# A change to a kernel

A Trainium2 kernel in Tile. Each change is traced through the code before it is run; then its result is given, and at the end why.

## The inputs

From the reference program:

~~~python
D_MODEL = 1024
BATCH = 1
SEQ = 1024
DEPTH = 2
DEC_BATCH = 8
DEC_SEQ = 16
PAST_LEN = 128
CHUNK = 64
N_LAYERS_A = DEPTH // 2
N_LAYERS_B = DEPTH - N_LAYERS_A
HEAD_DIM = 64
N_HEADS = D_MODEL // HEAD_DIM
N_KV_HEADS = 4
GROUP = N_HEADS // N_KV_HEADS
WINDOW_A = 128
LEFT_CHUNKS_A = WINDOW_A // CHUNK
LEFT_CHUNKS_B = 8
WINDOW_B = LEFT_CHUNKS_B * CHUNK
MAX_REL = 128
N_REL = 2 * MAX_REL + 1
D_FF = 4 * D_MODEL
EPS = 1e-6
NEG = -1e30
kernel_name = "yoco_chunk_stream_encoder_step"
_drawn_inputs = setup_inputs
def setup_inputs(seed: int = 0) -> dict:
    key = jax.random.key(seed)
    ks = jax.random.split(key, 24)
    nrm = lambda k, shape, scale: jax.random.normal(k, shape, jnp.float32) * scale
    len_a = min(WINDOW_A, PAST_LEN)
    len_b = min(WINDOW_B, PAST_LEN)
    qkv_w = (N_HEADS + 2 * N_KV_HEADS) * HEAD_DIM
    return {
        "x_prompt": nrm(ks[0], (BATCH, SEQ, D_MODEL), 1.0),
        "x_sample": nrm(ks[1], (DEC_BATCH, DEC_SEQ, D_MODEL), 1.0),
        "cache_k_a": nrm(ks[2], (N_LAYERS_A, DEC_BATCH, len_a, N_KV_HEADS, HEAD_DIM), 1.0),
        "cache_v_a": nrm(ks[3], (N_LAYERS_A, DEC_BATCH, len_a, N_KV_HEADS, HEAD_DIM), 1.0),
        "cache_k_b": nrm(ks[4], (DEC_BATCH, len_b, N_KV_HEADS, HEAD_DIM), 1.0),
        "cache_v_b": nrm(ks[5], (DEC_BATCH, len_b, N_KV_HEADS, HEAD_DIM), 1.0),
        "g_attn": 1.0 + nrm(ks[6], (DEPTH, D_MODEL), 0.05),
        "g_mlp": 1.0 + nrm(ks[7], (DEPTH, D_MODEL), 0.05),
        "w_qkv_a": nrm(ks[8], (N_LAYERS_A, D_MODEL, qkv_w), D_MODEL ** -0.5),
        "g_q_a": 1.0 + nrm(ks[9], (N_LAYERS_A, HEAD_DIM), 0.05),
        "g_k_a": 1.0 + nrm(ks[10], (N_LAYERS_A, HEAD_DIM), 0.05),
        "sink_a": nrm(ks[11], (N_LAYERS_A, N_HEADS), 0.5),
        "w_o_a": nrm(ks[12], (N_LAYERS_A, N_HEADS * HEAD_DIM, D_MODEL), (N_HEADS * HEAD_DIM) ** -0.5),
        "g_kv": 1.0 + nrm(ks[13], (D_MODEL,), 0.05),
        "w_kv": nrm(ks[14], (D_MODEL, 2 * N_KV_HEADS * HEAD_DIM), D_MODEL ** -0.5),
        "g_k_b": 1.0 + nrm(ks[15], (HEAD_DIM,), 0.05),
        "w_q_b": nrm(ks[16], (N_LAYERS_B, D_MODEL, N_HEADS * HEAD_DIM), D_MODEL ** -0.5),
        "g_q_b": 1.0 + nrm(ks[17], (N_LAYERS_B, HEAD_DIM), 0.05),
        "rel_bias_b": nrm(ks[18], (N_LAYERS_B, N_HEADS, N_REL), 0.5),
        "w_o_b": nrm(ks[19], (N_LAYERS_B, N_HEADS * HEAD_DIM, D_MODEL), (N_HEADS * HEAD_DIM) ** -0.5),
        "w_up": nrm(ks[20], (DEPTH, D_MODEL, D_FF), D_MODEL ** -0.5),
        "w_down": nrm(ks[21], (DEPTH, D_FF, D_MODEL), D_FF ** -0.5),
    }
def setup_inputs(seed=0):
    import zlib
    import numpy as np
    out = dict(_drawn_inputs(seed))
    spreads = {}
    factors = {'g_q_a': 4.268, 'g_q_b': 8.0, 'sink_a': 7.199}
    for name, (base, spread) in spreads.items():
        noise = np.random.default_rng([zlib.crc32(name.encode()), seed]).standard_normal(out[name].shape)
        drawn = base * np.exp(spread * noise) if base else spread * noise
        out[name] = __import__('jax').numpy.asarray(drawn.astype(out[name].dtype))
    for name, factor in factors.items():
        out[name] = (out[name] * factor).astype(out[name].dtype)
    return out
~~~

## The kernel

This version passes the check below. Parts that the changes do not touch are left out, as marked.

~~~python
from contextlib import ExitStack, nullcontext
import numpy as np
import concourse.bass as bass
import concourse.tile as tile
from concourse import mybir
F32 = mybir.dt.float32
F32R = mybir.dt.float32r
AF = mybir.ActivationFunctionType
ALU = mybir.AluOpType
AX = mybir.AxisListType
PE = mybir.EngineType.PE
P = 128
D = 1024
KC = D // P
NT = 8
ST = NT
NTILE = NT + 1
H = 16
KV = 4
G = 4
HD = 64
FF = 4096
FB = 256
# ... lines 24 to 29 stand in the diff
NREL = 257
SLOPES = [float(np.float32(2.0) ** np.float32(-8.0 * h / H)) for h in range(1, H + 1)]
C_BA = 0
C_SA = 256
C_SL2 = 544
C_SLS = 560
C_OH = 564
C_W = 568
def shape_constants():
    c = np.zeros((P, C_W), np.float32)
    q = np.arange(P)[:, None]
    k = np.arange(2 * P)[None, :]
    ba = np.abs(q + P - k).astype(np.float32)
    ba[:64, 192:256] = BIG
    ba[64:, 0:64] = BIG
    c[:, C_BA : C_BA + 256] = ba
    sa = np.full((P, 288), BIG, np.float32)
    i = np.arange(16)
    for hh in range(4):
        for b in range(2):
            r = slice(b * 64 + hh * 16, b * 64 + hh * 16 + 16)
            sa[r, b * P : (b + 1) * P] = P + i[:, None] - np.arange(P)[None, :]
            sa[r, 256 + b * 16 : 256 + b * 16 + 16] = np.abs(i[:, None] - i[None, :])
    c[:, C_SA : C_SA + 288] = sa
    s = np.array(SLOPES, np.float32)
    c[:, C_SL2 : C_SL2 + H] = s * s / HD
    c[:, C_SLS : C_SLS + KV] = s.reshape(KV, G).T[np.arange(P) % 64 // 16]
    c[:, C_OH : C_OH + G] = np.arange(P)[:, None] % 64 // 16 == np.arange(G)
    return c
def halves(t):
    return [t[:, 0:4], t[:, 4:8]]
class Build:
    def __init__(self, tc, ins, outs):
        self.tc = tc
        self.nc = tc.nc
        self.ins = ins
        self.outs = outs
    def psum(self, role, shape, name):
        pool, tag = self.roles[role]
        return pool.tile(shape, F32, tag=tag, name=name)
    def psum_pools(self, st, name, banks, roles):
        pools = {}
        for tag, (bufs, _) in banks.items():
            pools[tag] = st.enter_context(
                self.tc.tile_pool(
                    name=f"ps_{name}_{tag}", bufs=bufs, space=bass.MemoryType.PSUM,
                    reuse_waits="tile",
                )
            )
        self.roles = {r: (pools[t], t) for r, t in roles.items()}
    def pool(self, st, name, bufs=1, side=None):
        return st.enter_context(
            self.tc.tile_pool(name=name, bufs=bufs, side=side, reuse_waits="tile")
        )
    def pad(self, st, name, n, side=None):
        self.pool(st, name, side=side).tile([P, n], F32, tag="pad", name="pad")
    def split(self, hi, lo, src, hi_eng="act", lo_eng="dve"):
        nc = self.nc
        if hi_eng == "act":
            a = nc.scalar.copy(hi, src)
        elif hi_eng == "pool":
            a = nc.gpsimd.tensor_copy(hi, src)
        else:
            a = nc.vector.tensor_copy(hi, src)
        e = nc.vector if lo_eng == "dve" else nc.gpsimd
        return a, e.tensor_tensor(lo, src, hi.bitcast(F32), ALU.subtract)
    def raw(self, shape):
        self.nraw += 1
        pool, tag = self.raws[self.nraw % len(self.raws)]
        return pool.tile(shape, F32, tag=tag, name=tag, bufs=2)
    def load_block(self, dst, w, n0, g, ks=range(0, KC, 2), first=False):
        nc = self.nc
        wr = w.rearrange("(k p) n -> p k n", p=P)
        for k0 in ks:
            raw = self.raw([P, 2, 512])
            step = 1 if first else 2
            for k in range(0, 2, step):
                self.gate = nc.sync.dma_start(
                    raw[:, k : k + step], wr[:, k0 + k : k0 + k + step, n0 : n0 + 512]
                )
# ... lines 110 to 158 left out
    def q_stage1(self, work, small, ps, t, nb, fold):
# ... lines 160 to 162 left out
        qr = work.tile([P, 8, HD], F32, tag="qr", name="qr", bufs=self.qrb)
# ... lines 164 to 178 left out
    def q_stage2(self, qpool, qr, t):
        pt = self.transpose_pairs(qr, 4)
        qT = qpool.tile([P, 2, G, P], F32R, tag="qT", name="qT", bufs=2)
# ... lines 182 to 197 left out
    def stack(self, src, even, odd):
        a, b = slice(0, 64), slice(64, 128)
# ... lines 200 to 235 left out
    def k_transpose(self, ks, dst):
        a, b = slice(0, 64), slice(64, 128)
# ... lines 238 to 261 left out
    def load_halves(self, layer, half, t, a, b, e=None):
# ... lines 263 to 269 left out
    def pv_store(self, apool, pv, dst, j):
        nc = self.nc
        t = apool.tile([P, 512], F32, tag="pvt", name="pvt", bufs=2)
# ... lines 273 to 278 left out
    def pv_out(self, apool, pv, oT, j):
        nc = self.nc
        t = apool.tile([64, 2, 2, P], F32, tag="pvt", name="pvt", bufs=1)
# ... lines 282 to 290 left out
    def score_a(self, apool, small, t, j, qT, probs):
# ... lines 292 to 297 left out
        p = apool.tile([P, G, 256], F32, tag="p", name="p", bufs=self.pb)
# ... lines 299 to 335 left out
    def score_b(self, apool, small, t, j, qT, probs):
# ... lines 337 to 350 left out
        for i2 in range(0, G, 2):
# ... lines 352 to 355 left out
            elif far:
                sf = [self.psum("s", [P, 384], "ps_sf") for _ in range(2)]
# ... lines 358 to 376 left out
            for i in range(2):
                h = i2 + i
                p = apool.tile([P, 640], F32, tag="p", name="p", bufs=self.pb)
# ... lines 380 to 388 left out
                ps.append(p)
            h2 = slice(i2, i2 + 2)
# ... lines 391 to 399 left out
    def score_w(self, apool, small, t, j, qT, probs):
# ... lines 401 to 408 left out
        for i2 in range(0, G, 2):
            sl = [self.psum("s", [P, 512], "ps_s")[:, 0:W] for _ in range(2)]
# ... lines 411 to 427 left out
            for i in range(2):
                h = i2 + i
                p = apool.tile([P, 640], F32, tag="p", name="p", bufs=self.pb)
# ... lines 431 to 434 left out
                ps.append(p)
            h2 = slice(i2, i2 + 2)
# ... lines 437 to 448 left out
    def unit(self, up, small, layer, bp, j, v8, gq8, cache_k, cache_v):
# ... lines 450 to 473 left out
        if "p" in self.engs:
            yield
            a, b = slice(0, 64), slice(64, 128)
# ... lines 477 to 512 left out
        for b in range(2):
            r = slice(b * 64, b * 64 + 64)
# ... lines 515 to 527 left out
        for b in range(2):
            c = slice(b * 64, b * 64 + 64)
# ... lines 530 to 561 left out
    def wo_phase(self, layer, sx, x8, wo):
        nc = self.nc
        with ExitStack() as st:
# ... lines 565 to 568 left out
            lo, hi = slice(0, 512), slice(512, 1024)
            def O(t, z):
# ... lines 571 to 575 left out
                else:
                    xs[t] = work.tile([P, D], F32, tag="x", name="x", bufs=3)
# ... lines 578 to 592 left out
            def M(t):
                x = xs[t]
                for n in range(2) if t not in self.wo_done else ():
                    nn = slice(n * 512, n * 512 + 512)
# ... lines 597 to 612 left out
                tt(s[0], x2[:, lo], x2[:, hi], ALU.add)
                tt(s[1], s[0], x1[:, lo], ALU.subtract)
                tt(s[2], x1[:, lo], x2[:, lo], ALU.subtract)
                tt(s[3], x1[:, hi], s[1], ALU.subtract)
                return [x1[:, lo], x1[:, hi], x2[:, hi], *s]
            def T(i, src):
                c = slice(i * P, i * P + P)
                for p in (0, 1, 2, 3, 4, 5, 6):
                    turn(src[p], sx[p], c, slice(0, 4))
            order = WO_ORDER[layer]
            ready, pend = set(), []
            z = 0
            for t in order[:2]:
                O(t, z % 2)
                z += t not in self.wo_done
            for n, t in enumerate(order):
                if n + 2 < NTILE:
                    O(order[n + 2], z % 2)
                    z += order[n + 2] not in self.wo_done
                M(t)
                ready.add(t)
                for f in pend:
                    f()
                pend = []
                if t == ST:
                    def sample():
                        for h in range(2):
                            turn(xs[ST][:, h * 512 : h * 512 + 512], x8, slice(0, P), slice(4 * h, 4 * h + 4))
                    pend.append(sample)
                elif (t + 4) % NT in ready:
                    i = t % 4
                    T(i, S(i))
            for f in pend:
                f()
    def combos(self, a11, a12, a21, a22, s):
        tt = self.nc.vector.tensor_tensor
        tt(s[0], a21, a22, ALU.add)
        tt(s[1], s[0], a11, ALU.subtract)
        tt(s[3], a12, s[1], ALU.subtract)
        tt(s[2], a11, a21, ALU.subtract)
    def mm3(self, ps, ah, al, bh, bl, first, last):
        mm = self.nc.tensor.matmul
        a = mm(ps, ah, bh, start=first, stop=False, skip_group_check=True)
        mm(ps, ah, bl, start=False, stop=False, skip_group_check=True)
        return a, mm(ps, al, bh, start=False, stop=last, skip_group_check=True)
    def behind(self, a, b):
        self.tc.add_manual_dep(b.ins, a.ins.name, AFTER, reason="order")
    def follow(self, a, b):
        if self.pe is not None:
            self.behind(self.pe, a)
        self.pe = b
    def up_pools(self, st, layer):
        sx = [None] * 8
        for p in (6, 2, 3, 5, 7, 4, 1, 0):
            pool = self.pool(st, f"h{p}_{layer}", side="right")
            shape = [P, KC, P] if p == 7 else [P, 4, NT // 2 * P]
            sx[p] = [pool.tile(shape, F32R, tag=f"sx{v}", name="sx") for v in range(2)]
        qp = self.pool(st, f"uq{layer}", side="right")
        rp = self.pool(st, f"ur{layer}", side="right")
        return sx[:7], sx[7], (qp, rp)
    def up_raw(self, layer, pools, b):
        rp = pools[1]
        wu = self.ins["w_up"][layer].rearrange("(h k p) n -> h p k n", h=2, p=P)
        raw = []
        for h in range(2):
            r = rp.tile([P, 4, FB], F32, tag="r", name="ru", bufs=3)
            self.nc.sync.dma_start(r, wu[h, :, :, b * FB : (b + 1) * FB])
            raw.append(r)
        return raw
    def mlp_up(self, layer, sx, x8, rp, raw0):
        nc = self.nc
        tt = nc.vector.tensor_tensor
        with ExitStack() as st:
            self.psum_pools(
                st, f"up{layer}", dict(x=(2, 1), z=(2, 1), y=(2, 1), s=(1, 1), t=(1, 1)),
                dict(x="x", y="y", z="z", s="s", t="t"),
            )
            groups = [[f"t0{n}" for n in (1, 2, 0, 3)] + ["q00", "q01"], ["t11", "t12"], ["t10", "t13"], ["q10", "q11"]]
            home = {}
            for n, tags in enumerate(groups):
                wp = self.pool(st, f"uw{n}_{layer}")
                home.update((t, wp) for t in tags)
            hp = self.pool(st, f"uh{layer}")
            def weights(b):
                raw = self.up_raw(layer, rp, b) if b else raw0
                quad = []
                for h in range(2):
                    q = [
                        take(f"q{b % 2}{v}") if h else rp[0].tile([P, 4, FB], F32R, tag=f"q{v}", name="wq")
                        for v in range(2)
                    ]
                    self.split(q[0], q[1], raw[h])
                    quad.append(q)
                b11, b12 = raw[0][:, :, 0:P], raw[0][:, :, P:FB]
                b21, b22 = raw[1][:, :, 0:P], raw[1][:, :, P:FB]
                t = b11, b22, b12, b21
                tt(t[0], b12, b11, ALU.subtract)
                tt(t[2], b22, b12, ALU.subtract)
                tt(t[1], b22, t[0], ALU.subtract)
                tt(t[3], b21, t[1], ALU.subtract)
                ts = [None] * 4
                for n in (1, 2, 0, 3):
                    w = take(f"t{b % 2}{n}")
                    self.split(w[:, 0], w[:, 1], t[n])
                    ts[n] = w[:, 0], w[:, 1]
                q = lambda h, n: [quad[h][v][:, :, n * P : n * P + P] for v in range(2)]
                return quad, [q(0, 0), q(1, 0), q(1, 1), ts[3], ts[0], ts[1], ts[2]]
            def act(t, src):
                a = nc.scalar.activation(t, src, AF.Relu)
                nc.scalar.activation(t, t, AF.Square)
                return a
            def sample(quad):
                s8 = self.psum("s", [P, FB], "ps_s8")
                z = []
                for h in range(2):
                    for k in range(4):
                        kk = h * 4 + k
                        z.append(self.mm3(
                            s8, x8[0][:, kk], x8[1][:, kk], quad[h][0][:, k], quad[h][1][:, k],
                            kk == 0, kk == KC - 1,
                        ))
                self.follow(z[0][0], z[-1][1])
                h8 = hp.tile([P, FB], F32, tag="h8", name="h8")
                self.marks = [act(h8, s8)]
                return h8
            def turn(b, h8):
                t8 = self.psum("t", [P, 2, P], "ps_t8")
                for h in range(2):
                    nc.tensor.transpose(t8[:, h], h8[:, h * P : h * P + P], self.ident)
                h8t = hp.tile([P, 2, 2, P], F32R, tag="h8t", name="h8t")
                self.split(h8t[:, 0], h8t[:, 1], t8)
                nc.gpsimd.dma_start(self.h8d[b], h8t.bitcast(F32))
            def tokens(blk, quad, ws, e, c, with_sample):
                w = c.stop - c.start
                v = [z[:, c] for z in e]
                def product(ps, p, first, last):
                    (wh, wl), (sh, sl) = ws[p], sx[SIDE[p]]
                    z = [
                        self.mm3(
                            ps, wh[:, k], wl[:, k], sh[:, k, c], sl[:, k, c],
                            first and k == 0, last and k == 3,
                        )
                        for k in range(4)
                    ]
                    self.follow(z[0][0], z[-1][1])
                X = self.psum("x", [P, 512], "ps_x")[:, 0:w]
                Y = self.psum("y", [P, 512], "ps_y")[:, 0:w]
                Z = self.psum("z", [P, 512], "ps_z")[:, 0:w]
                product(X, 0, True, True)
                nc.scalar.copy(v[0], X)
                product(Z, 1, True, True)
                tt(v[0], Z, v[0], ALU.add)
                act(v[0], v[0])
                product(X, 5, False, True)
                nc.scalar.copy(v[1], X)
                if with_sample:
                    h8 = sample(quad)
                product(X, 6, False, True)
                a = nc.scalar.copy(v[3], X)
                product(Y, 4, True, True)
                b = tt(v[3], Y, v[3], ALU.add)
                if with_sample:
                    self.marks += [a, b]
                act(v[3], v[3])
                product(X, 3, False, True)
                act(v[2], X)
                if with_sample:
                    turn(blk, h8)
                product(Y, 2, False, True)
                tt(v[1], Y, v[1], ALU.add)
                act(v[1], v[1])
            def wtile(tag):
                return home[tag].tile([P, 4, FB] if tag[0] == "q" else [P, 2, 4, P], F32R, tag=tag, name="w")
# ... lines 786 to 803 stand in the diff
        wd = self.ins["w_down"][layer].rearrange("(b h p) n -> h p b n", h=2, p=P)
        with ExitStack() as st:
            self.psum_pools(st, f"dn{layer}", dict(y=(4, 1), x=(4, 1)), dict(x="x", y="y"))
            kinds = dict(
                s=([P, 2, 4, 512], F32R), w=([P, 2, 4, 512], F32R), h=([P, 4, 2, 2, P], F32R),
                r=([P, 4, 512], F32), p=([P, 4, D], F32),
            )
            homes = {}
            def fresh(tag):
                shape, dt = kinds[tag[0]]
                return homes[tag].tile(shape, dt, tag=tag, name=tag)
            slots = {}
            def place(name, *tags, side=None):
                pool = self.pool(st, f"d{name}{layer}", side=side)
                for t in tags:
                    homes[t] = pool
                    slots[t] = fresh(t)
            def take(tag):
                return slots.pop(tag) if tag in slots else fresh(tag)
            for n, tags in enumerate((("p0",), ("w2",), ("s2",), ("r5", "r6"), ("h8",), ("s1",), ("w1",), ("s0",))):
                place(f"e{n}_", *tags, side="right")
            place("a", "w0", "r1")
            place("b", "r2")
            place("c", "r3")
            place("d", "r4")
            xp = self.pool(st, f"dx{layer}")
            xs = {}
            for t in range(NT // 2, NT):
                xs[t] = xp.tile([P, D], F32, tag=f"x{t}", name="x")
            self.bias_tiles(xp)
            xp.tile([P, 504], F32, tag="pad", name="pad")
            place("g", "r0")
            yp = self.pool(st, f"dy{layer}")
            for t in (ST, 0, 1):
                xs[t] = yp.tile([P, D], F32, tag=f"x{t}", name="x")
            yp = self.pool(st, f"dz{layer}")
            for t in (2, 3):
                xs[t] = yp.tile([P, D], F32, tag=f"x{t}", name="x")
            self.pe = self.sp = None
            self.nr = 0
            def take_raw():
                self.nr += 1
                return take(f"r{RORDER[(self.nr - 1) % 7]}")
            N = [slice(0, 512), slice(512, 1024)]
            ns = NFB // 4
            count = 0
            for s in range(ns):
                b = [[None, None], [None, None]]
                svs = {}
                def load(dst, src):
                    a = nc.sync.dma_start(dst, src)
                    if s == 0:
                        if self.sp is not None:
                            self.behind(self.sp, a)
                        self.sp = a
                def load_b(h, n):
                    r = take_raw()
                    load(r, wd[h, :, s * 4 : s * 4 + 4, N[n]])
                    b[h][n] = r
                def load_s(p):
                    nonlocal count
                    z = take(f"s{count % 3}")
                    svs[p] = z, f"w{(count + (count >= 9) + (count >= 16)) % 3}"
                    count += 1
                    load(z[:, 1].bitcast(F32), self.hd[s][:, p])
                def wsplit(p, src):
                    w = take(svs[p][1])
                    self.cut = self.split(w[:, 0], w[:, 1], src)
                    return w[:, 0], w[:, 1]
                def ssplit(p):
                    z = svs[p][0]
                    self.cut = self.split(z[:, 0], z[:, 1], z[:, 1].bitcast(F32))
                    return z[:, 0], z[:, 1]
                def load_x(*ts):
                    for t in ts if s == 0 else ():
                        load(xs[t], self.xd[t])
                if layer == 0 and s == 1:
                    self.prep_bias(self.dp)
                def load_h():
                    h8 = take("h8")
# ... lines 884 to 903 left out
                def product(banks, w, sv, first, done):
                    for i in range(4):
                        c = slice(i * P, i * P + P)
# ... lines 907 to 930 left out
                X = [bank("x") for _ in range(4)]
# ... lines 932 to 948 left out
                Z = [bank("y") for _ in range(4)]
# ... lines 950 to 963 left out
                Y = [bank("y") for _ in range(4)]
# ... lines 965 to 996 left out
    def prep_bias(self, dp):
        nc = self.nc
        with ExitStack() as st:
# ... lines 1000 to 1010 left out
            def fsrc(h, off, n, nh, hs, w):
                return bass.AP(
                    tensor=ra.tensor, offset=ra.offset + h * P * 384 + 127 + off,
                    ap=[[383, n], [hs * P * 384, nh], [1, w]],
# ... lines 1015 to 1017 left out
            for h4 in range(G):
                for b in range(2):
                    r = slice(b * 64 + h4 * 16, b * 64 + h4 * 16 + 16)
# ... lines 1021 to 1025 left out
    def load_gains(self, pool):
        nc, I = self.nc, self.ins
        g = pool.tile([5 * KC, P], F32, tag="pvt", name="g", bufs=1)
# ... lines 1029 to 1047 left out
    def run(self):
        nc, tc = self.nc, self.tc
        I = self.ins
# ... lines 1051 to 1057 left out
        with ExitStack() as top:
            cp = self.pool(top, "const")
            self.pad(top, "edge", 104, "right")
            dp = top.enter_context(tc.tile_pool(name="dram", bufs=1, space=bass.MemoryType.DRAM))
# ... lines 1062 to 1078 left out
            self.oTd = [
                [
                    [dram([P, 2 if t < NT and CFG[l]["o2"] else 1, 4, P], f"oTd{l}_{b}_{t}")
# ... lines 1082 to 1088 left out
            self.hd = [dram([P, 7, 4, 512], f"hd{n}") for n in range(NFB // 4)]
            self.h8d = [dram([P, 2, 2, P], f"h8d{n}") for n in range(NFB)]
            self.qT8d = [[dram([P, 512], f"qT8d{l}_{j}") for j in range(KV)] for l in range(2)]
# ... lines 1092 to 1101 left out
            for layer in range(2):
                with ExitStack() as st:
# ... lines 1104 to 1114 left out
                    with ExitStack() as more:
                        self.wa.append(self.pool(more, f"wb{layer}"))
                        wo = self.attention(layer)
                    sx, x8, rp = self.up_pools(st, layer)
                    raw0 = self.up_raw(layer, rp, 0)
                    self.wo_phase(layer, sx, x8, wo)
                    low.close()
                    self.mlp_up(layer, sx, x8, rp, raw0)
                self.mlp_down(layer, y if layer else lambda t: self.xd[t])
    def sinks(self, ring):
        nc, I = self.nc, self.ins
# ... lines 1126 to 1140 left out
    def attention(self, layer):
        nc, I = self.nc, self.ins
# ... lines 1143 to 1158 left out
        with ExitStack() as st:
# ... lines 1160 to 1171 left out
            self.scratch = lambda s, d, n: work.tile(s, d, tag="scr", name=n, bufs=2)
# ... lines 1173 to 1185 left out
            def X(t):
                if A and t == ST:
                    xr[t] = apool.tile([P, D], F32, tag="qT", name="x", bufs=2)
                elif A:
                    xr[t] = work.tile([P, D], F32, tag="x", name="x", bufs=2)
                elif t == ST:
                    nb = cfg["bias_bufs"]
                    x = ring.tile([P, G, 256], F32, tag="biasB", name="x", bufs=nb)
# ... lines 1194 to 1197 left out
            def N(t, at="h"):
# ... lines 1199 to 1203 left out
                elif at == "p" and A:
                    hh = apool.tile([P, 2, 4, P], F32R, tag="p", name="hh", bufs=cfg["p_bufs"])
                    hl = apool.tile([P, 2, 4, P], F32R, tag="p", name="hl", bufs=cfg["p_bufs"])
                    hh, hl = ([z[:, 0], z[:, 1]] for z in (hh, hl))
                elif at == "pt":
                    hh = [apool.tile([P, 4, P], F32R, tag="pth", name="hh") for _ in range(2)]
                    hl = [apool.tile([P, 4, P], F32R, tag="ptl", name="hl") for _ in range(2)]
                else:
                    n = cfg["p_bufs"]
                    hh = [apool.tile([P, 4, P], F32R, tag="p", name="hh", bufs=n) for _ in range(2)]
                    hl = [apool.tile([P, 4, P], F32R, tag="p", name="hl", bufs=n) for _ in range(2)]
# ... lines 1215 to 1220 left out
            def spill(t):
                for z in range(2):
                    c = slice(4 * z, 4 * z + 4)
# ... lines 1224 to 1234 left out
            def chunks(t, w, done, role):
                ps = []
                def chunk(k):
                    if k == 0:
                        ps.append(self.psum(role, [P, 512], "ps_mm"))
# ... lines 1240 to 1256 left out
            def Q1(t, nb, role="m"):
                def done(ps):
                    qss[t] = self.q_stage1(work, small, ps, t, nb, A)
                return chunks(t, lambda: wq[nb], done, role)
# ... lines 1261 to 1296 left out
            def V(g, fills=()):
# ... lines 1298 to 1306 left out
                for i, (get, *r) in enumerate(l):
                    if not cfg["sf"]:
                        pend.append((self.p_split(apool, get), *r))
                    for _ in range(-(-ns * i // n), -(-ns * (i + 1) // n)):
                        next(scores, None)
                    if cfg["sf"]:
                        pend.append((self.p_split(apool, get), *r))
# ... lines 1314 to 1329 left out
            def WO(t, half):
# ... lines 1331 to 1336 left out
                elif kind == 1:
                    oh = work.tile([P, 4, P], F32R, tag="qr", name="oh", bufs=self.qrb)
                    ol = work.tile([P, 4, P], F32R, tag="qr", name="ol", bufs=self.qrb)
# ... lines 1340 to 1344 left out
                if home == "x":
                    xt = work.tile([P, D], F32, tag="x", name="xo", bufs=2)
# ... lines 1347 to 1354 left out
                def chunk(i):
# ... lines 1356 to 1359 left out
                    nn = slice(n * 512, n * 512 + 512)
# ... lines 1361 to 1366 left out
            def bias_b(j):
                b = ring.tile([P, G, 256], F32, tag="biasB", name="biasB", bufs=cfg["bias_bufs"])
# ... lines 1369 to 1375 left out
            wq = {}
# ... lines 1377 to 1416 left out
            if 1 not in psp:
                wq[0] = self.wslot()
                self.load_block(wq[0], wq_src, 0, gq)
# ... lines 1420 to 1436 left out
            if 1 in psp:
                wq[0] = self.wslot()
                for k0 in range(0, KC, 2):
                    self.load_split(wq[0], 1, [k0, k0 + 1])
# ... lines 1441 to 1458 left out
            for _ in range(cfg["la"] - 2):
# ... lines 1460 to 1488 left out
            def load(n, i):
                if n == 0:
                    if i == 0:
                        wq[1] = self.wslot()
                    if 2 not in psp:
                        self.load_block(wq[1], wq_src, 512, gq, [2 * i])
                    else:
                        self.load_split(wq[1], 2, [2 * i, 2 * i + 1])
# ... lines 1497 to 1544 left out
            for _ in u_prev:
# ... lines 1546 to 1610 left out
def kernel(**inputs):
# ... lines 1612 to 1624 left out
    for i, (shape, dtype) in enumerate(_OUTS):
        dt = mybir.dt.from_np(np.dtype(dtype))
        outs.append(nc.dram_tensor(f"out_{i}", shape, dt, kind="ExternalOutput").ap())
# ... lines 1628 to 1631 left out
~~~

## The check

Each version is built for the chip and then run in the instruction-level simulator with its race detector on. The run must end, and the outputs must be finite and agree with the reference within bounds. A version can fail by a data race, a semaphore race, a deadlock, NaN or inf, wrong values, a read of memory that it has not written, or a refusal by the build. The simulator fills memory that was never written with NaN and refuses most reads of bytes that still belong to an earlier tile. Tile gives a tile its slot at its first write; tiles of one tag take their slots in the order in which the code first writes them, while other ready work may be reordered; a deadlock over slots is found when the kernel is built.

## Change 1, to the kernel above

~~~diff
--- before.py
+++ after.py
@@ -24,6 +24,7 @@
 NFB = FF // FB
 SIDE = (0, 1, 6, 2, 3, 4, 5)
 HB = 11
+EARLY_BLOCKS = 2
 RORDER = (0, 1, 5, 2, 3, 6, 4)
 EPS = 1e-6
 BIG = 1e30
@@ -786,18 +787,28 @@
             new = {t: wtile(t) for tags in groups for t in tags}
             take = lambda tag: new.pop(tag) if tag in new else wtile(tag)
             self.pe = None
-            for b in range(NFB):
-                quad, ws = weights(b)
-                e = [hp.tile([P, 512], F32, tag="h", name="hc", bufs=HB) for _ in range(4)]
-                if b == 0:
-                    tokens(b, quad, ws, e, slice(0, 256), False)
-                    tokens(b, quad, ws, e, slice(256, 512), True)
-                else:
-                    tokens(b, quad, ws, e, slice(0, 512), True)
-                s = [hp.tile([P, 512], F32, tag="h", name="hs", bufs=HB) for _ in range(3)]
+            halves = [slice(0, 256), slice(256, 512)]
+            def htile(name):
+                return hp.tile([P, 512], F32, tag="h", name=name, bufs=HB)
+            def finish(b, e):
+                s = [htile("hs") for _ in range(3)]
                 self.combos(*e, [s[0], s[1], e[2], s[2]])
                 for p, z in enumerate((e[0], e[1], e[3], s[0], s[1], e[2], s[2])):
                     nc.gpsimd.dma_start(self.hd[b // 4][:, p, b % 4], z)
+            begun = []
+            for b in range(EARLY_BLOCKS):
+                quad, ws = weights(b)
+                e = [htile("hc") for _ in range(4)]
+                tokens(b, quad, ws, e, halves[0], False)
+                begun.append((b, quad, ws, e))
+            for b, quad, ws, e in begun:
+                tokens(b, quad, ws, e, halves[1], True)
+                finish(b, e)
+            for b in range(EARLY_BLOCKS, NFB):
+                quad, ws = weights(b)
+                e = [htile("hc") for _ in range(4)]
+                tokens(b, quad, ws, e, slice(0, 512), True)
+                finish(b, e)
     def mlp_down(self, layer, out):
         nc = self.nc
         tt = nc.vector.tensor_tensor
~~~

### Trace

1. The diff, hunk by hunk.
 - Hunk 1 adds the constant `EARLY_BLOCKS = 2`. No memory is touched.
 - Hunk 2 rewrites the block loop of `mlp_up`. It adds a local `halves` list and the helpers `htile` (tag `h`, `bufs=HB`) and `finish` (the combos and the seven stores to `self.hd`).
 - The order for blocks 0 and 1 becomes: `weights(0)`, block 0 columns 0:256, `weights(1)`, block 1 columns 0:256, block 0 columns 256:512 with the sample, `finish(0)`, block 1 columns 256:512 with the sample, `finish(1)`.
 - Blocks 2 to 15 keep the whole-width form. Tags whose lifetimes move are `h`, `h8`, `h8t`, `q0`, `q1`, `q00`, `q01`, `q10`, `q11`, `t00`..`t13` and the raw tag `r`. The PSUM tags `x`, `y`, `z`, `s`, `t` are used in a new order.

2. Names. Does the local `halves` hide the module function `def halves(t)` from a call inside `mlp_up`? The printed body of `mlp_up` and its nested functions never calls `halves(`. Other methods still see the module function. `finish` gets `b` and `e` as arguments, and `htile` and `nc` are closed over, as `hp` is in `htile`. The names resolve.

3. Tag `h`, 11 slots. Block 0 takes 4 `hc` tiles and block 1 takes 4, which makes 8. `finish(0)` takes 3 `hs` tiles, which makes 11. `finish(1)` needs 3 more, so it waits for tiles of block 0. Those are released by the stores `nc.gpsimd.dma_start(self.hd[b // 4][:, p, b % 4], z)` of `finish(0)`, which need nothing from `finish(1)`. In each block all four `hc` tiles are first written during the 0:256 pass (`v[0]`, `v[1]`, `v[3]`, `v[2]`), and 256:512 fills the rest before `combos` reads the whole tile. This tag does not block by itself.

4. Raw tag `r`, 3 slots. `raw0` holds two tiles. `up_raw(layer, rp, 1)` takes the third slot, and its second tile waits for the first `raw0` tile. The readers of that one are the splits and the subtractions of `weights(0)`, all before any token work. This wait ends.

5. Weight tiles with the block parity in their tag. `take(f"t{b % 2}{n}")` and `take(f"q{b % 2}{v}")` give block 0 the tags `t0n` and `q0v`, and block 1 the tags `t1n` and `q1v`. Two live blocks have disjoint slots here. Block 2 reuses block 0's after block 0 has finished in the new order. These are fine.

6. Weight tiles without the parity. Are there any? In `weights`, the expression is `take(f"q{b % 2}{v}") if h else rp[0].tile([P, 4, FB], F32R, tag=f"q{v}", name="wq")`. For `h == 0` the tag is `q0` or `q1` whatever `b` is.
 `rp` here is the pair `(qp, rp)` from `up_pools`, so `rp[0]` is `qp = self.pool(st, f"uq{layer}", side="right")`. `pool` has the default `bufs=1`, and the `tile` call passes no `bufs`. So block 0 and block 1 share one slot for `q0` and one slot for `q1`.

7. Who reads block 0's `q0` and `q1`, and how late? `weights` returns `[q(0, 0), q(1, 0), q(1, 1), ts[3], ...]`, and `q(0, 0)` slices `quad[0]`. So `ws[0]` is the low half of both tiles.
 `product(X, 0, True, True)` reads it in every `tokens` call, the call `tokens(0, quad, ws, e, slice(256, 512), True)` included. `sample(quad)` in that same call also reads `quad[0][0][:, k]` and `quad[0][1][:, k]`. The last accessor of block 0's `q0` and `q1` is therefore in the second pass over block 0.

8. Who writes block 1's `q0` and `q1`, and what hangs on that? `self.split(q[0], q[1], raw[h])` in `weights(1)` is their first write. It needs the single slot, which block 0's tile gives up only after all its accessors, the matmuls of step 7 among them.
 `tokens(1, ..., halves[0], False)` begins with `product(X, 0, True, True)`, which reads that new tile. So block 1's first pass needs block 0's second pass to have finished.

9. Could the scheduler simply run block 0's second pass first? Test the reverse edge.
 - `product` ends with `self.follow(z[0][0], z[-1][1])`. `follow` calls `self.behind(self.pe, a)` and then sets `self.pe = b`. It chains each product's first matmul to the last matmul of the product traced before it. The first product of block 0's 256:512 pass is chained to the last product of block 1's 0:256 pass (`product(Y, 2, ...)`). The value of `AFTER` is not printed, but the reason given is "order".
 - Independently, `X = self.psum("x", ...)` has two slots (`x=(2, 1)`). Its tiles are first written in code order: block 0 first pass, block 1 first pass, block 0 second pass. The third cannot be written before the second. `Y` and `Z` have the same order.
 So block 0's second pass needs block 1's first pass to have at least begun, and by the chain its products come after all the products of that pass.

10. The cycle, in full. Block 1's `q0` split waits for the slot held by block 0's `q0`. That slot waits for the matmuls of `tokens(0, halves[1])`. Those wait for `tokens(1, halves[0])` by the PSUM tag order and the PE chain. Its first product waits for block 1's `q0` split. Nothing outside the ring can break it.
 In the old loop, both column ranges of block 0 preceded `weights(1)`, so the one slot was free in time.

11. Remaining places. `self.marks` is set by each `sample` and extended by the two entries after it, once per block, as earlier. `h8` and `h8t` are single-slot, but each block's `sample` and `turn` run in block order. The stores to `self.hd` and `self.h8d` keep their indices. The pools and shapes are the same, so space does not grow. Operands stay at 256 or 512 columns, each within one 2 KiB PSUM bank as the Trainium skill requires.

12. Weighing. One fault was found, and it holds on every schedule: two blocks are kept live while `q0` and `q1` have one slot each. It is a wait on slots, so it is met when the kernel is built, in layer 0's `mlp_up`, before any value is computed. No race or stale read can come first, since the second tile never gets the slot. The forecast is a deadlock found at the build.

Verdict before the run: it deadlocks (chance of passing: 3 in 100).

### Result

The version deadlocked.

~~~text
DeadlockException: Deadlock detected!
Tile wq_5963 (needed by I-5965, InstTensorCopy from kernel.py::90) is waiting for a slot of tag 'q0' of pool 'uq0' (bufs=1); all of that tag's slots are held by wq_5836.
Tile r0_9570 (needed by I-9571, InstDMACopy from kernel.py::865) is waiting for a slot of tag 'r0' (without tag= or offset=, a tile's tag is its name) of pool 'dg0' (bufs=1); all of that tag's slots are held by r0_9024.
Tile ru_6388 (needed by I-6389, InstDMACopy from kernel.py::680) is waiting for a slot of tag 'r' of pool 'ur0' (bufs=3); all of that tag's slots are held by ru_5959, ru_5961, ru_6386.
If the tiles on a line above must be live at the same time, raise bufs= for their tag or give some of them another tag.
  line 1639, in kernel: with tile.TileContext(nc, **TC_KW) as tc:
~~~

## Trying a fix

Steps 6 to 10 found this: wq_5963, block 1's `q0` in `uq0` (bufs=1), waits for wq_5836, block 0's. The `r0` and `ru` lines are likely knock-on waits. Block 0's pair must be rebuilt after block 1 finishes, from a reload, because `weights` overwrites its raw tiles.

~~~diff
--- before.py
+++ after.py
@@ -802,5 +802,15 @@
                 tokens(b, quad, ws, e, halves[0], False)
                 begun.append((b, quad, ws, e))
-            for b, quad, ws, e in begun:
+            for b, quad, ws, e in begun[::-1]:
+                if b < EARLY_BLOCKS - 1:
+                    wu = self.ins["w_up"][layer].rearrange("(h k p) n -> h p k n", h=2, p=P)
+                    r = rp[1].tile([P, 4, FB], F32, tag="r", name="ru", bufs=3)
+                    nc.sync.dma_start(r, wu[0, :, :, b * FB : (b + 1) * FB])
+                    quad[0] = [
+                        rp[0].tile([P, 4, FB], F32R, tag=f"q{v}", name="wq")
+                        for v in range(2)
+                    ]
+                    self.split(quad[0][0], quad[0][1], r)
+                    ws[0] = [z[:, :, 0:P] for z in quad[0]]
                 tokens(b, quad, ws, e, halves[1], True)
                 finish(b, e)
~~~

Block 0's first pair now has its last reader in its first pass, so block 1 gets the slots. Block 1 finishes first, then block 0 reads a rebuilt pair. Both early first-half passes remain. The `h` peak stays at 11, tag `r` at 3 slots, and no pool grows, where doubling `q0` and `q1` would add 8 KiB per partition. The risks are hidden ordering edges in left-out lines and the use of `self.marks`, which still ends with block 15. Chance of passing: 84 in 100.

The patched version passed the check.

The run confirms that, with the rebuild of block 0's `q0` and `q1` pair placed in the code after block 1's second pass, the build and check pass; the patched version was not run on a chip. It cures the fault and keeps both early passes. It gives up finishing block 0 first and adds one load and one split. The try's "must be rebuilt after block 1 finishes" is too strict: the slots come free once block 1's accesses to its own pair have ended, the last of which are the `h == 0` matmuls of its `sample`. Another place to mend is the `q{v}` `tile` call, with `bufs=2`; whether its 8 KiB fits was not tried.

## Why change 1 failed

The code sets the rule: in a pool opened with the default `bufs=1`, a tag whose `tile` call passes no `bufs` has one slot, and a new tile gets it only after the last access to the tile before it. In the original loop the same `tile` line was protected because both passes over block 0 preceded `weights(1)`.

On a chip. The build stops while the instructions are being ordered, so no program exists and nothing reaches a chip.

The trace in hindsight. Steps 6 to 10 decided it, with step 6 finding the tag without parity.

Step 8 overstates one edge: "block 1's first pass needs block 0's second pass to have finished". Only the matmuls of `product(X, 0, True, True)` and the `h == 0` matmuls of `sample` read those tiles in that pass. Products 6, 4, 3 and 2 come after `sample` and need not have ended. The ring stands without them.

Step 9 rested partly on the unprinted value of `AFTER`, but it backed the edge with the `ps_x` slot order.

The patched version keeps the one slot per tag and the early first passes, so its pass bears out that the block on `q0` was the fault met at the build.

To carry over. When a loop is reordered so that two blocks are live together, list every tile the first block still reads in its later pass, and check that each tag carries the block parity, has a slot for both blocks, or has its tile rebuilt before the later pass and after the other block's last access to its own tile.
